# A change to a kernel

A Trainium2 kernel in raw Bass. Each change is traced through the code before it is run; then its result is given, and at the end why.

## The inputs

From the reference program:

~~~python
D_MODEL = 1024
BATCH = 1
SEQ = 512
DEPTH = 2
CHUNK = 64
D_FF = 2816
SSD_WIDTH = D_MODEL // 2
SSD_HEAD_DIM = 64
SSD_HEADS = SSD_WIDTH // SSD_HEAD_DIM
SSD_GROUPS = 2
SSD_STATE = 64
SSD_CONV = 4
SSD_CONV_DIM = SSD_WIDTH + 2 * SSD_GROUPS * SSD_STATE
HG_WIDTH = D_MODEL - SSD_WIDTH
HG_HEADS = 8
HG_VAL_HEAD = HG_WIDTH // HG_HEADS
HG_KEY_HEAD = 64
HG_KEY_DIM = HG_HEADS * HG_KEY_HEAD
HG_CHUNK = 16
D_MIX = SSD_WIDTH + HG_WIDTH
D_PROJ = SSD_WIDTH + SSD_CONV_DIM + SSD_HEADS + 2 * HG_KEY_DIM + 2 * HG_WIDTH
NORM_EPS = 1e-6
kernel_name = "hymba_ssd_hgrn2_macaron_trunk"
_drawn_inputs = setup_inputs
def setup_inputs(seed: int = 0) -> dict:
    key = jax.random.key(seed)
    ks = jax.random.split(key, 24)
    f32 = jnp.float32
    def nrm(k, shape, fan_in):
        return jax.random.normal(k, shape, f32) * (fan_in ** -0.5)
    def gain(k, shape):
        return 1.0 + 0.05 * jax.random.normal(k, shape, f32)
    u = jax.random.uniform(ks[11], (DEPTH, SSD_HEADS), f32)
    dt0 = jnp.exp(u * (jnp.log(0.1) - jnp.log(0.001)) + jnp.log(0.001))
    dt_bias = dt0 + jnp.log(-jnp.expm1(-dt0))
    return {
        "x": jax.random.normal(ks[0], (BATCH, SEQ, D_MODEL), f32),
        "ffn1_norm": gain(ks[1], (DEPTH, D_MODEL)),
        "ffn1_w_gate": nrm(ks[2], (DEPTH, D_MODEL, D_FF), D_MODEL),
        "ffn1_w_up": nrm(ks[3], (DEPTH, D_MODEL, D_FF), D_MODEL),
        "ffn1_w_down": nrm(ks[4], (DEPTH, D_FF, D_MODEL), D_FF),
        "mix_norm": gain(ks[5], (DEPTH, D_MODEL)),
        "w_in": nrm(ks[6], (DEPTH, D_MODEL, D_PROJ), D_MODEL),
        "ssd_conv_w": nrm(ks[7], (DEPTH, SSD_CONV, SSD_CONV_DIM), SSD_CONV),
        "ssd_conv_b": 0.02 * jax.random.normal(ks[8], (DEPTH, SSD_CONV_DIM), f32),
        "ssd_dt_bias": dt_bias,
        "ssd_a_log": jnp.log(jax.random.uniform(ks[9], (DEPTH, SSD_HEADS), f32, 1.0, 16.0)),
        "ssd_d": gain(ks[10], (DEPTH, SSD_HEADS)),
        "ssd_norm_w": gain(ks[12], (DEPTH, SSD_WIDTH)),
        "hg_lb_logits": 0.5 * jax.random.normal(ks[13], (DEPTH, HG_KEY_DIM), f32),
        "hg_norm_w": gain(ks[14], (DEPTH, HG_VAL_HEAD)),
        "w_out": nrm(ks[15], (DEPTH, D_MIX, D_MODEL), D_MIX),
        "ffn2_norm": gain(ks[16], (DEPTH, D_MODEL)),
        "ffn2_w_gate": nrm(ks[17], (DEPTH, D_MODEL, D_FF), D_MODEL),
        "ffn2_w_up": nrm(ks[18], (DEPTH, D_MODEL, D_FF), D_MODEL),
        "ffn2_w_down": nrm(ks[19], (DEPTH, D_FF, D_MODEL), D_FF),
        "final_norm": gain(ks[20], (D_MODEL,)),
    }
def setup_inputs(seed=0):
    import zlib
    import numpy as np
    out = dict(_drawn_inputs(seed))
    spreads = {}
    factors = {'ssd_conv_b': 2.851}
    for name, (base, spread) in spreads.items():
        noise = np.random.default_rng([zlib.crc32(name.encode()), seed]).standard_normal(out[name].shape)
        drawn = base * np.exp(spread * noise) if base else spread * noise
        out[name] = __import__('jax').numpy.asarray(drawn.astype(out[name].dtype))
    for name, factor in factors.items():
        out[name] = (out[name] * factor).astype(out[name].dtype)
    return out
~~~

## The kernel

This version passes the check below. Parts that the changes do not touch are left out, as marked.

~~~python
import numpy as np
import concourse.bass as bass
from concourse import mybir
from concourse.alu_op_type import AluOpType as ALU
from contextlib import ExitStack
F32 = mybir.dt.float32
F32R = mybir.dt.float32r
I32 = mybir.dt.int32
ACT = mybir.ActivationFunctionType
AX = mybir.AxisListType
P = 128
DEPTH = 2
T = 512
# ... lines 14 to 96 left out
def trunk_kernel(nc, x_cols, cols, first_norm, logits, lead, up1, dn1, mix, dt_in, up2, dn2, out):
    ctx = ExitStack()
    with ctx:
        def sb(name, shape, dt=F32, at=ctx):
            return at.enter_context(nc.sbuf_tensor(name, shape, dt))
        def ev(name, per=0, before=0, credit=0):
            return Event(ctx.enter_context(nc.semaphore(name)), per, before, credit)
# ... lines 104 to 116 left out
        ones = sb("ones", [P, 1])
# ... lines 118 to 136 left out
        sq = sb("sq", [P, T])
# ... lines 138 to 194 left out
        sqb = put("sqb", [P, T], 58)
# ... lines 196 to 204 left out
        ps = ctx.enter_context(nc.psum_tensor("ps", [P, 8, T], F32))
        def bank(i):
            return ps[:, i, :]
# ... lines 208 to 213 left out
        GROUP0 = (TC - 1) * P
# ... lines 215 to 246 left out
        dve_step = ctx.enter_context(nc.semaphore("dve_step"))
# ... lines 248 to 273 left out
        cb_masked = ev("cb_masked", 2)
        dt_tok = ev("dt_tok", 1)
        dist = ev("dist", 2 * NP)
        hexp = ev("hexp", 4 * NP)
        key_mul = ev("key_mul", 2 * NP)
        query_mul = ev("query_mul", 2 * NP)
        turned = ev("turned", NP)
        score = ev("score", 2 * NP)
        score_masked = ev("score_masked", 2 * NP)
        kd_tok = ev("kd_tok", NP)
        v_tok = ev("v_tok", TC)
        contrib = ev("contrib", NP)
        decay = ev("decay", 1)
        level = ev("level", 6 * NP)
        cleared = ev("cleared", 1)
        state = ev("state", NP)
        o_done = ev("o_done", NP)
        o_out = ev("o_out", 2 * NP)
        head_raw = ev("head_raw", 1)
        head_copied = ev("head_copied", 1)
        head_sum = ev("head_sum", 1)
        head_split = ev("head_split", 1)
        head_turned = ev("head_turned", 1)
        head_rows = ev("head_rows", 1)
        head_norm = ev("head_norm", 1)
        head_spread = ev("head_spread", NP)
        head_used = ev("head_used", NP)
        hg_y = ev("hg_y", NP)
        hg_high = ev("hg_high", NP)
        hg_low = ev("hg_low", NP)
        x_tok = ev("x_tok", NP)
        sums = ev("sums", 2 * NP)
        sums_exp = ev("sums_exp", 2 * NP)
        last_sums = ev("last_sums", 1)
        to_end = ev("to_end", 1)
        to_end_exp = ev("to_end_exp", 1)
        seg = ev("seg", 2 * NP * TC)
        seg_exp = ev("seg_exp", 2 * NP)
        xdt_made = ev("xdt_made", NP)
        xde_made = ev("xde_made", NP)
        lm_made = ev("lm_made", 2 * NP)
        cx_made = ev("cx_made", 2 * NP)
        s_contrib = ev("s_contrib", NP)
        s_state = ev("s_state", NP)
# ... lines 318 to 323 stand in the diff
        ssd_y = ev("ssd_y", NP)
        ssd_high = ev("ssd_high", NP)
        ssd_low = ev("ssd_low", NP)
        out_turned = ev("out_turned")
        out_act = ev("out_act")
        out_dve = ev("out_dve")
        block = ctx.enter_context(nc.Block())
        @block.sync
        def _(sp):
            for m in range(KD):
                sp.dma_start(x[:, m, :], x_cols[m]).then_inc(x_in[m].sem, 16)
                q, part = m % NS, slice(m // NS * LW, m // NS * LW + LW)
                sp.dma_start(raw[:, q, part], lead[0, q, :, part])\
                    .then_inc((full if m >= NS else lead_in)[q].sem, 16)
            with sp.Fori(0, DEPTH) as l:
                def load(w, q, dst, src):
                    sp.wait_ge(split.sem, split.upto(l, w - NS))
                    sp.dma_start(dst, src).then_inc(full[q].sem, 16)
                def ffn(wb, up, dn, i0):
                    with sp.Fori(0, UP_BLOCKS // NS - i0) as i:
                        for q in range(NS):
                            load(wb + NS * i0 + NS * i + q, q, raw[:, q, :], up[l, NS * i + q])
                    for m in range(KD):
                        for s, (j0, j1) in enumerate(DN_PIECES):
                            w = wb + UP_BLOCKS + 3 * m + s
                            load(w, w % NS, raw[:, w % NS, 0:(j1 - j0) * P], dn[l, m, :, j0 * P:j1 * P])
                ffn(0, up1, dn1, 1)
                for i, (n, k0, k1) in enumerate(PBLOCKS):
                    w = MIX0 + i
                    if n < 0:
                        load(w, w % NS, raw[:, w % NS, :], mix[l, mix_row(n, k0)])
                    else:
                        load(w, w % NS, raw[:, w % NS, 0:(k1 - k0) * P],
                             mix[l, mix_row(n), :, k0 * P:k1 * P])
                for m in range(KD):
                    w = OUT0 + m
                    load(w, w % NS, raw[:, w % NS, :], mix[l, MIX_ROWS + m])
                ffn(FFN2, up2, dn2, 0)
                for q in range(NS):
                    load(W + q, q, raw[:, q, :], lead[l + 1, q])
                sp.wait_ge(dt_w.sem, dt_w.upto(l, 0))
                sp.dma_start(dtw[:], dt_in[l + 1]).then_inc(dtw_in.sem, 16)
            for c in range(TC):
                sp.wait_ge(out_act.sem, c + 1)
# ... lines 368 to 372 left out
        def _(pool):
            def made(ins, n):
                ins.then_inc(consts.sem, 1)
                pool.wait_ge(consts.sem, n)
# ... lines 377 to 379 left out
            made(pool.memset(ones[:], 1.0), 3)
# ... lines 381 to 398 left out
        def _(act):
# ... lines 400 to 403 left out
            def squares(l, k):
                act.wait_ge(x_sum.sem, x_sum.upto(l, k - 1))
                act.activation(sq[:], x[:, k % KD, :], ACT.Square).then_inc(x_sq.sem, 1)
# ... lines 407 to 432 left out
            with act.Fori(0, DEPTH) as l:
# ... lines 434 to 464 left out
                        residual(l, k0 + m, par[:, gain0 + m:gain0 + m + 1], c == 1 and m == KD - 1)
                        hi(w + 2 + NS)
                act.wait_ge(par_set.sem, par_set.upto(l, 0))
                ffn(0, 0, 0, WN)
                def ready(e, k=0):
                    act.wait_ge(e.sem, e.upto(l, k))
                def do(e, out, in_, f, **kw):
                    act.activation(out, in_, f, **kw).then_inc(e.sem, 1)
                def do_tanh(kind, src):
                    i = TANHS.index(kind)
                    ready(tanh_used, i - 2)
                    do(tanh, th[:, i % 2, :], src, ACT.Tanh)
                def conv_src(t):
                    return {"B": bf[:], "C": cf[:]}[t] if isinstance(t, str) else xs[:, t % 2, :]
                def conv_start(t, n):
                    i = {"B": CONV_B, "C": CONV_C}.get(t, t)
                    ready(proj_out, n)
                    do(conv_first, conv_src(t), xr[:, 0:T], ACT.Identity,
                       scale=par[:, CW + 4 * i:CW + 4 * i + 1], bias=par[:, CB + i:CB + i + 1])
                def conv_tanh(t):
                    ready(conv, CONVS.index(t))
                    do_tanh(("cv", t), conv_src(t))
                def plain_tanh(kind, p):
                    ready(proj_out, AT[kind, p])
                    do_tanh((kind, p), g2[:, 0, :])
                def hg_exps(p):
                    ready(dist, 2 * p)
                    do(hexp, e2[p % 2][:], e1[p % 2][:], ACT.Exp, scale=-1.0)
                    do(hexp, e1[p % 2][:], e1[p % 2][:], ACT.Exp)
                    do(hexp, e3[p % 2][:], b[:, p, :], ACT.Exp)
                    ready(dist, 2 * p + 1)
                    do(hexp, e4[p % 2][:], e4[p % 2][:], ACT.Exp)
                def keys_copy(p):
                    ready(turned, p)
                    do(kd_tok, kdt[:, 0:TC - 1, :].rearrange("p c n -> p (c n)"), bank(3)[:, 0:T - P], ACT.Copy)
                def values_copy():
                    ready(blk, LAST_BLOCK[-1])
                    for c in range(TC):
                        do(v_tok, vt[:, c, :], bank(4 + c), ACT.Copy, scale=rt[:, c:c + 1])
                def hg_out(p):
                    ready(o_done, p)
                    do(o_out, km[:, p, :], bank(7), ACT.Square)
                    do(o_out, b[:, p, :], bank(7), ACT.Copy)
# ... lines 508 to 513 stand in the diff
                    for h in range(2):
                        k = 2 * p + h
                        ready(sums, k)
                        if p >= 1:
                            ready(s_state, p - 1)
                        do(sums_exp, eh[:, h, :], bank(4 + h), ACT.Exp)
                    if p == 0:
                        ready(head_raw)
                        do(head_copied, hsq[:], bank(7), ACT.Copy)
                    if p:
                        ready(y_done, p - 1)
                    for h in range(2):
                        k = 2 * p + h
                        for c in range(TC):
                            do(seg, lm[:, h, c * P:(c + 1) * P], in_tiles(bank(4 + h))[:, c, :], ACT.Relu,
                               scale=-1.0, bias=dts[:, 1, c, k:k + 1])
                    for h in range(2):
                        k = 2 * p + h
                        ready(seg, TC * k + TC - 1)
                        do(seg_exp, lm[:, h, :], lm[:, h, :], ACT.Exp, scale=-1.0)
                    if p:
                        ssd_sq(p - 1)
                def ssd_hi(p):
                    ready(ssd_y, p)
                    do(ssd_high, shi[:, p, :], y2[:, p % 3, :], ACT.Copy)
                def hg_hi(p):
                    ready(hg_y, p)
                    do(hg_high, ohi[:, p, :], b[:, p, :], ACT.Copy)
                def gate_log(p):
                    ready(f_gate, p)
                    act.activation(vt[:, p, :], km[:, p, :], ACT.Ln, bias=1.0)
                    do(f_log, b[:, p, :], km[:, p, :], ACT.Ln, scale=par[:, LB + p:LB + p + 1], bias=1.0)
                def gate_inverse(p):
                    ready(f_log, p)
                    do(f_inv, inv[p][:], vt[:, p, :], ACT.Exp, scale=-1.0)
                def chunk_decays():
                    def ends(j0, j1, step=1):
                        return b[:].rearrange("p a (c j i) -> p (a c) j i", j=CT, i=CH)[:, :, j0:j1:step, CH - 1]
                    ready(f_sum, NP - 1)
                    act.activation(dq[:, :, 1:CT], ends(0, CT - 1), ACT.Exp)
                    act.activation(dk[:, :, 0:CT - 1], ends(1, CT), ACT.Exp)
                    act.activation(df[0][:, :, 0:CT // 2 - 1], ends(1, CT // 2), ACT.Exp)
                    act.activation(df[1][:, :, 1:CT // 2], ends(CT // 2, CT - 1), ACT.Exp)
                    act.activation(f2[:, :, 0:CT:4], ends(1, CT, 4), ACT.Exp)
# ... lines 558 to 562 left out
                for n, (kind, pr) in enumerate(PROJ):
# ... lines 564 to 567 left out
                    if kind == "f":
                        ready(proj_out, n)
                        do(f_exp, km[:, pr, :], g2[:, pr % 2, :], ACT.Exp, scale=-1.0)
# ... lines 571 to 579 left out
                    if n in (AT["f", 1], AT["f", 3]):
                        gate_log(pr - 1)
                        if pr == 1:
                            ready(dt_exp)
                            do(dt_log, wend[:], wend[:], ACT.Ln, bias=1.0)
                        gate_log(pr)
# ... lines 586 to 602 left out
                    if kind == "q" and pr:
                        plain_tanh("q", pr)
# ... lines 605 to 622 left out
                    if kind == "xs":
                        conv_start(pr, n)
                        if pr == 1:
                            ready(head_turned)
                            do(head_rows, hrow[:], bank(6)[0:40, :], ACT.Copy)
                        conv_tanh(pr)
                    if kind == "z":
                        plain_tanh("z", pr)
                        if pr == 0:
                            hg_out(3)
                        ssd_exps(pr)
                    if n == AT["xs", 2]:
                        hg_hi(0)
                    if kind == "g" and pr:
                        plain_tanh("g", pr)
                        if pr == 2:
# ... lines 639 to 641 left out
                        hg_hi(pr)
# ... lines 643 to 659 left out
        def _(dve):
# ... lines 661 to 663 left out
            def rsqrt(e, rms, bk, at, n, scale):
                src, minus_half, tmp = (bank(bk)[:, at + i * n:at + i * n + n] for i in range(3))
                did(ts(minus_half, src, -0.5 * scale, -0.5 * EPS, ALU.mult, ALU.add))
                settle()
                did(ts(rms[:].bitcast(I32), minus_half.bitcast(I32), -0.5, MAGIC, ALU.mult, ALU.add))
                for step in range(3):
# ... lines 670 to 674 left out
                    ins = stt(rms[:], tmp, 1.5, rms[:], ALU.add, ALU.mult)
# ... lines 676 to 691 left out
            def sum_of_squares(l, k):
                m = k % KD
                dve.wait_ge(x_sq.sem, x_sq.upto(l, k))
                if m == 0:
                    dve.tensor_copy(acc[:], sq[:]).then_inc(x_sum.sem, 1)
                else:
                    dve.wait_ge(x_sum.sem, x_sum.upto(l, k - 1))
                    tt(acc[:], acc[:], sq[:], ALU.add).then_inc(x_sum.sem, 1)
# ... lines 700 to 709 left out
            did(tt(pick2[:], ident[0:40, 0:8], ident[0:40, 32:40], ALU.add))
            did(tt(sel[:], ident[:, 0:8], ident[:, 32:40], ALU.add))
            for i in (64, 96):
                settle()
                did(tt(sel[:], sel[:], ident[:, i:i + 8], ALU.add))
# ... lines 715 to 719 left out
            def first_sum(m):
                dve.wait_ge(x_sq.sem, m + 1)
                if m == 1:
                    tt(acc[:], sq8[:, 0, :], sq8[:, 1, :], ALU.add).then_inc(x_sum.sem, 1)
                elif m:
                    dve.wait_ge(x_sum.sem, m)
                    tt(acc[:], acc[:], sq8[:, m, :], ALU.add).then_inc(x_sum.sem, 1)
# ... lines 727 to 740 left out
            with dve.Fori(0, DEPTH) as l:
# ... lines 742 to 747 left out
                def ready(e, k=0):
                    dve.wait_ge(e.sem, e.upto(l, k))
                def made(e, ins):
                    ins.then_inc(e.sem, 1)
# ... lines 752 to 756 left out
                def gate_bounds():
                    did(ts(par[:, CW:SN], par[:, CW:SN], 0.5, None, ALU.mult))
                    did(ts(par[:, NEGA:NEGA + 8], par[:, NEGA:NEGA + 8], -1.0, None, ALU.mult))
                    did(tt(lt[:, 0, :], lg[:, 0, :], lg[:, 1, :], ALU.add))
# ... lines 761 to 765 left out
                    did(tt(lt[:, 2, :], lp[:, 0, :], lp[:, 1, :], ALU.add))
# ... lines 767 to 771 left out
                    did(ts(par[:, OLB:OLB + NP], par_all[:, l, LB:LB + NP], -1.0, 1.0, ALU.mult, ALU.add))
                def ffn(c, wb, k0, gain0):
# ... lines 774 to 800 left out
                    for m in range(KD):
                        def down(m):
                            ready(blk, wb + UP_BLOCKS + 3 * m + 2)
                            return stt(x[:, m, :], bank(DOWN + m % 2), 0.5, x[:, m, :], ALU.mult, ALU.add)
# ... lines 805 to 826 left out
                def silu(kind, half, dst, e=None):
                    i = TANHS.index(kind)
                    ready(tanh, i)
                    made(tanh_used, stt(dst, th[:, i % 2, :], 1.0, half, ALU.add, ALU.mult))
# ... lines 831 to 833 left out
                def log_gate(p):
# ... lines 835 to 837 left out
                    made(f_sum, dve.tensor_tensor_scan(b[:, p, :], keep16[:], b[:, p, :], 0.0,
                                                       ALU.mult, ALU.add))
# ... lines 840 to 846 left out
                def dt_first():
# ... lines 848 to 850 left out
                    did(tt(dts[:, 0], dts[:, 0], each_tile(par[:, DTB:DTB + 8]), ALU.add))
                    settle()
                    made(dt_abs, stt(wend[:], dts[:, 0], -1.0, dts[:, 0], ALU.mult, ALU.min))
                def dt_rest():
                    ready(dt_log)
                    did(stt(dts[:, 0], dts[:, 0], 0.0, wend[:], ALU.max, ALU.add))
# ... lines 857 to 864 left out
                def convolve(t):
                    dst = {"B": bf[:], "C": cf[:]}[t] if isinstance(t, str) else xs[:, t % 2, :]
                    i = {"B": CONV_B, "C": CONV_C}.get(t, t)
                    ready(conv_first, CONVS.index(t))
                    for k in range(1, 4):
                        if k > 1:
                            settle()
                        ins = stt(dst, xr[:, k:T + k], col(CW + 4 * i + k), dst, ALU.mult, ALU.add)
# ... lines 873 to 877 left out
                def conv_out(t):
                    dst = {"B": bf[:], "C": cf[:]}[t] if isinstance(t, str) else xs[:, t % 2, :]
                    silu(("cv", t), dst, dst)
# ... lines 881 to 910 left out
                def hg_tables():
# ... lines 912 to 914 left out
                    def products(dst, decays, firsts):
                        did(dve.tensor_tensor_scan(dst, decays, firsts, 0.0, ALU.mult, ALU.add))
# ... lines 917 to 924 left out
                def times(p, dst, src, table, cs, js, j=CT):
# ... lines 926 to 929 left out
                    made(level, tt(by_chunk(dst, j)[:, cs, js, :], by_chunk(src, j)[:, cs, js, :],
# ... lines 931 to 955 left out
                def hg_states(p):
                    ready(contrib, p)
                    did(dve.tensor_copy(hs[:, 0, :], bank(3)[:, 0:HALF]))
                    for c in range(1, TC - 1):
                        settle()
                        ins = stt(hs[:, c, :], hs[:, c - 1, :], dtile[:, TC * p + c:TC * p + c + 1],
                                  bank(3)[:, HALF * c:HALF * c + HALF], ALU.mult, ALU.add)
# ... lines 963 to 977 left out
                    ready(to_end_exp)
                    did(tt(wend[:], wend[:], dts[:, 0], ALU.mult))
                def ssd_inputs(p):
                    xtok = bank(3).rearrange("p (c h n) -> p c h n", c=TC, h=2)
                    ready(x_tok, p)
                    if p == 0:
                        settle()
                    made(xde_made, tt(xde[:].rearrange("p c (h n) -> p c h n", h=2), xtok,
                                      by_head(wend[:], p), ALU.mult))
                    if p:
                        ready(y_done, p - 1)
                    made(xdt_made, tt(xdt[:].rearrange("p c (h n) -> p c h n", h=2), xtok,
                                      by_head(dts[:, 0], p), ALU.mult))
                def ssd_main(p):
                    g = p // 2
                    gg = slice(HALF * g, HALF * g + HALF)
                    for h in range(2):
                        ready(sums_exp, 2 * p + h)
                        made(cx_made, tt(cx[gg, h, :], cf[gg, :], eh[gg, h, :], ALU.mult))
                    for h in range(2):
                        ready(seg_exp, 2 * p + h)
                        made(lm_made, tt(in_tiles(lm[:, h, :]), in_tiles(lm[:, h, :]), cbm[:, g], ALU.mult))
                def ssd_states(p):
                    g = p // 2
                    gg = slice(HALF * g, HALF * g + HALF)
                    ready(s_contrib, p)
                    did(dve.tensor_copy(st[gg, 1, :], bank(6)[gg, 0:P]))
                    for c in range(2, TC):
                        for h in range(2):
                            hh = slice(HALF * h, HALF * h + HALF)
                            if h == 0:
                                settle()
                            ins = stt(st[gg, c, hh], st[gg, c - 1, hh], eh[gg, h, c * P - P + P - 1:c * P - P + P],
                                      bank(6)[gg, (c - 1) * P + HALF * h:(c - 1) * P + HALF * h + HALF],
                                      ALU.mult, ALU.add)
                            if c == TC - 1 and h == 1:
                                made(s_state, ins)
                            else:
                                did(ins)
                def ssd_gate(p):
                    ready(y_done, p)
                    if p == 3:
                        ready(ssd_low, 0)
# ... lines 1021 to 1026 stand in the diff
                def ssd_norm(p):
                    ready(group_spread, p // 2)
                    made(ssd_y, stt(y2[:, p % 3, :], y2[:, p % 3, :], col(SN + p), bank(7), ALU.mult, ALU.mult))
                def ssd_lo(p):
                    ready(ssd_high, p)
                    made(ssd_low, tt(slo[:, p, :], y2[:, p % 3, :], shi[:, p, :].bitcast(F32), ALU.subtract))
                def head_parts():
                    by_head = rh[:].rearrange("p (c h) -> p c h", c=TC)
                    did(dve.memset(rhl[:].bitcast(F32).rearrange("p c m -> p (c m)"), 0.0))
                    did(dve.tensor_copy(hpick[:], pick2[:].bitcast(F32).unsqueeze(2).to_broadcast([40, 2 * NP, HALF])))
                    settle()
                    ready(head_norm)
                    did(dve.tensor_copy(rhl[:, :, 0:8], by_head))
                    settle()
                    made(head_split, tt(rhl[:, :, 32:40], by_head, rhl[:, :, 0:8].bitcast(F32), ALU.subtract))
                def hg_norm(p, bk):
                    ready(head_spread, p)
                    made(head_used, stt(b[:, p, :], b[:, p, :], col(HN), bank(bk), ALU.mult, ALU.mult))
                    ready(head_used, p)
                def hg_gate(p):
                    ready(tanh_used, TANHS.index(("g", p)))
                    made(hg_y, tt(b[:, p, :], b[:, p, :], gs[:, p % 2, :], ALU.mult))
                def hg_lo(p):
                    ready(hg_high, p)
                    if p == 3:
                        ready(group_sum, 1)
                    made(hg_low, tt(olo[p][:], b[:, p, :], ohi[:, p, :].bitcast(F32), ALU.subtract))
                did(dve.memset(xr[:, 0:3], 0.0))
                did(dve.memset(f2[:].rearrange("p a j -> p (a j)"), 1.0))
                did(dve.memset(dq[:, :, 0], 0.0))
                did(dve.memset(dk[:, :, CT - 1], 0.0))
                did(dve.memset(df[0][:, :, CT // 2 - 1], 0.0))
                did(dve.memset(df[1][:, :, 0], 0.0))
                did(ts(first8[:], keep16[:, 0:2 * NP * TC * CT:2], -1.0, 1.0, ALU.mult, ALU.add))
                did(ts(first4[:], keep16[:, 0:4 * NP * TC * CT // 2:4], -1.0, 1.0, ALU.mult, ALU.add))
                norm_copy(l, 1)
                settle()
                for n, (kind, pr) in enumerate(PROJ):
                    if n != AT["q", 0]:
                        evac(n)
                    if n == AT["f", 1]:
                        dt_first()
                    if n == AT["f", 2]:
                        dt_rest()
                        log_gate(0)
                        log_gate(1)
                    if kind == "f":
                        gate_bound(pr)
                    if n == AT["f", 3]:
                        hg_dist(0)
                        gate_key(0)
                        gate_key(1)
                        dt_out()
                        log_gate(2)
                        log_gate(3)
                        gate_key(2)
                        gate_key(3)
                        ends()
                    if n == AT["q", 0]:
                        evac(n)
                        hg_k(0)
                        hg_tables()
                        settle()
                        key_levels(0)
                        q_silu(0)
                        hg_q(0)
                        query_levels(0)
                        hg_dist(1)
                        hg_k(1)
                        ready(cleared)
                    if n in (AT["q", 1], AT["q", 2], AT["q", 3]):
                        q_silu(pr)
                        hg_mask(pr - 1)
                        hg_states(pr - 1)
                        hg_q(pr)
                        key_levels(pr)
                        query_levels(pr)
                    if kind in ("B", "C"):
                        p = 2 if kind == "B" else 3
                        hg_dist_first(p)
                        convolve(kind)
                        hg_dist_end(p)
                        conv_out(kind)
                        hg_k(p)
                    if n == AT["g", 0]:
                        ready(proj_out, n)
                        silu(("g", 0), g2[:, 0, :], gs[:, 0, :])
                        cb_mask()
                    if kind == "xs":
# ... lines 1116 to 1121 stand in the diff
                        conv_out(pr)
                        if pr == 2:
                            hg_norm(0, 3)
                            hg_gate(0)
# ... lines 1126 to 1136 stand in the diff
                            ssd_gate(pr - 1)
                        ssd_main(pr)
                        if pr == 0:
                            ready(head_sum)
                            rsqrt(head_norm, rh, 7, 0, TC * 8, 1.0 / HALF)
                            head_parts()
                    if n == AT["g", 1]:
                        ssd_states(3)
                        ready(proj_out, n)
                        silu(("g", 1), g2[:, 0, :], gs[:, 1, :])
                        hg_gate(1)
                        ssd_norm(0)
                        ssd_norm(1)
                        hg_norm(2, 3)
                        hg_norm(3, 4)
                        hg_lo(1)
                    if n == AT["g", 2]:
                        ready(proj_out, n)
                        silu(("g", 2), g2[:, 0, :], gs[:, 0, :])
                        ssd_lo(0)
# ... lines 1157 to 1162 stand in the diff
                group_rsqrt(1)
                hg_lo(3)
                ssd_norm(2)
                ssd_norm(3)
                ssd_lo(2)
                ssd_lo(3)
                for m in range(KD):
                    def mixed(m):
                        ready(blk, OUT0 + m)
                        return stt(x[:, m, :], bank(MIXED[m]), 1.0, x[:, m, :], ALU.mult, ALU.add)
                    residual(l, KD + m, col(WN + KD + m), mixed)
                ffn(1, FFN2, 2 * KD, WN + 2 * KD)
                assert own.n == DVE_STEPS, own.n
            own.base, own.n = ahead + DEPTH * DVE_STEPS, 0
            dve.wait_ge(last_log.sem, 1)
            minus_half, tmp = (bank(NORM)[:, i * TC:i * TC + TC] for i in (1, 2))
            did(ts(minus_half, bank(NORM)[:, 0:TC], -0.5 / D, -0.5 * EPS, ALU.mult, ALU.add))
            dve.wait_ge(last_exp.sem, 1)
            settle()
            did(tt(tmp, minus_half, rt[:], ALU.mult))
            settle()
            did(tt(tmp, tmp, rt[:], ALU.mult))
            settle()
            stt(rt[:], tmp, 1.5, rt[:], ALU.add, ALU.mult).then_inc(norm_rms.sem, 1)
            dve.wait_ge(norm_rms.sem, norm_rms.upto(DEPTH, 0))
            for c in range(TC):
                dve.wait_ge(out_turned.sem, OUT_BACK[c])
                dve.tensor_scalar(stage[:, c, T:2 * T], bank(OUT_BANKS[TC + c]), rt[:, c:c + 1], None,
                                  ALU.mult).then_inc(out_dve.sem, 1)
        @block.tensor
        def _(pe):
            mm = pe.matmul
            pe.wait_ge(consts.sem, 10)
            def products(dst, q, piece, moving, start, stop):
                s = slice(piece * P, piece * P + P)
                mh, ml = moving
                mm(dst, whi[:, q, s], mh, start=start, stop=False)
                mm(dst, whi[:, q, s], ml, start=False, stop=False)
                return mm(dst, wlo[:, q, s], mh, start=False, stop=stop)
            def norm_products(l, ph):
                pe.wait_ge(x_sum.sem, x_sum.upto(l, KD * ph - 1))
                for c in range(TC):
                    last = mm(bank(NORM)[:, c:c + 1], acc[:, c * P:(c + 1) * P], ones[:, 0:1],
                              start=True, stop=True)
                last.then_inc(norm_sum.sem, 1)
            def spread(e, dst, rms):
                for c in range(TC):
                    last = mm(dst[:, c * P:(c + 1) * P], rms[:, c:c + 1].to_broadcast([P, P]), ident[:],
# ... lines 1211 to 1217 left out
            with pe.Fori(0, DEPTH) as l:
                def ready(e, k=0):
                    pe.wait_ge(e.sem, e.upto(l, k))
# ... lines 1221 to 1286 left out
                def cols_of(c):
                    return slice(c * P, (c + 1) * P)
                def values(i, w):
                    q = w % NS
                    for c in range(TC):
                        for kk in range(2):
                            k = 2 * i + kk
                            rows = slice(kk * T, kk * T + T)
                            mm(bank(4 + c), hhi[:, k, cols_of(c)], whi[:, q, rows], start=k == 0, stop=False)
                            mm(bank(4 + c), hlo[:, k, cols_of(c)], whi[:, q, rows], start=False, stop=False)
                            last = mm(bank(4 + c), hhi[:, k, cols_of(c)], wlo[:, q, rows],
                                      start=False, stop=k == KD - 1)
                    last.then_inc(blk.sem, 1)
                def dt_products():
                    ready(dt_w)
                    for k in range(KD):
                        g = 32 * (k % 4)
                        last = mm(bank(7)[g:g + 32, :], wg[:, k, :], x[:, k, :], start=k < 4, stop=k >= 4)
                    last.then_inc(dt_raw.sem, 1)
                def dt_select():
                    ready(dt_copied)
                    for c in range(TC):
                        last = mm(bank(3)[:, c * 8:c * 8 + 8], dtq[:, cols_of(c)], sel[:], start=True, stop=True)
                    last.then_inc(dt_tokens.sem, 1)
                def dt_cumulate():
                    ready(dt_made)
                    mm(bank(3)[:, TC * 8:2 * TC * 8], causal[:], dts[:, 1].rearrange("p c h -> p (c h)"),
                       start=True, stop=True).then_inc(dt_sums.sem, 1)
                def chunk_ends():
                    ready(dt_tok)
                    mm(bank(3)[:, 2 * TC * 8:3 * TC * 8], ident[:, P - 1:P].to_broadcast([P, P]),
                       dts[:, 1].rearrange("p c h -> p (c h)"), start=True, stop=True).then_inc(last_sums.sem, 1)
                def sums_turn():
                    ready(to_end)
                    for c in range(TC):
                        last = mm(bank(3)[0:40, cols_of(c)], ahl[:, c, :].bitcast(F32), ident[:], start=True, stop=True)
                    last.then_inc(acb_turned.sem, 1)
                def b_turn():
                    ready(tanh_used, TANHS.index(("cv", "B")))
                    for c in range(TC):
                        last = pe.transpose(bank(4)[:, cols_of(c)], bf[:, cols_of(c)], ident[:])
                    last.then_inc(b_turned.sem, 1)
                def cb_products():
                    ready(tanh_used, TANHS.index(("cv", "C")))
                    ready(score_masked, 5)
                    for c in range(TC):
                        for g in range(2):
                            gg = slice(HALF * g, HALF * g + HALF)
                            last = mm(bank(5 + g)[:, cols_of(c)], bf[gg, cols_of(c)], cf[gg, cols_of(c)],
# ... lines 1336 to 1338 left out
                def hg_turn(p):
# ... lines 1340 to 1344 left out
                    for c in range(TC - 1):
                        last = pe.transpose(bank(3)[:, cols_of(c)], ks[:, cols_of(c)], ident[:])
# ... lines 1347 to 1355 left out
                def hg_tile_scores(p, c):
                    def scores(h, s0, t0, n, keys, queries):
                        c0 = c * P
                        hh = slice(HALF * h, HALF * h + HALF)
                        return mm(bank(5 + h)[s0:s0 + n, c0 + t0:c0 + t0 + n],
# ... lines 1361 to 1380 left out
                def hg_contribs(p):
                    ready(kd_tok, p)
                    for c in range(TC - 1):
                        for h in range(2):
                            hh = slice(HALF * h, HALF * h + HALF)
                            last = mm(bank(3)[hh, HALF * c:HALF * c + HALF], kdt[:, c, hh], value(p, c, h),
# ... lines 1387 to 1391 left out
                def hg_outs_inside(p):
# ... lines 1393 to 1395 left out
                    for c in range(TC):
                        for h in range(2):
                            hh = slice(HALF * h, HALF * h + HALF)
                            mm(bank(7)[hh, cols_of(c)], value(p, c, h), sm[:, p % 2, h, cols_of(c)],
# ... lines 1400 to 1403 left out
                def hg_outs_before(p):
                    for c in range(1, TC):
                        for h in range(2):
                            hh = slice(HALF * h, HALF * h + HALF)
                            last = mm(bank(7)[hh, cols_of(c)], hs[hh, c - 1, :], qs[hh, p % 2, cols_of(c)],
                                      start=False, stop=c == TC - 1, skip_group_check=True)
                    last.then_inc(o_done.sem, 1)
                def ssd_turn(p):
# ... lines 1412 to 1423 left out
                    for c in range(TC):
                        last = pe.transpose(bank(3)[:, cols_of(c)], xs[:, p % 2, cols_of(c)], ident[:])
                    last.then_inc(x_tok.sem, 1)
                    for h in range(2):
                        k = 2 * p + h
                        mm(bank(4 + h), pick2[:, k:k + 1].to_broadcast([40, P]), acbs[:],
                           start=True, stop=True).then_inc(sums.sem, 1)
                def ssd_contribs(p):
                    gg = slice(HALF * (p // 2), HALF * (p // 2) + HALF)
                    ready(xde_made, p)
                    if p:
                        ready(s_state, p - 1)
# ... lines 1436 to 1439 left out
                    for c in range(TC - 1):
                        last = mm(bank(6)[gg, cols_of(c)], bt[:, c, gg], xde[:, c, :], start=True, stop=True)
                    last.then_inc(s_contrib.sem, 1)
                def ssd_outs(p):
                    gg = slice(HALF * (p // 2), HALF * (p // 2) + HALF)
                    ready(s_state, p)
                    ready(lm_made, 2 * p + 1)
                    if p == 0:
                        ready(head_norm)
                    elif p < 3:
                        ready(y_gated, p - 1)
                    else:
                        ready(ssd_y, 1)
                    for c in range(TC):
                        for h in range(2):
                            hh = slice(HALF * h, HALF * h + HALF)
                            mm(bank(7)[hh, cols_of(c)], xdt[:, c, hh], lm[:, h, cols_of(c)],
                               start=c == 0, stop=False, skip_group_check=True)
                    for c in range(1, TC):
                        for h in range(2):
                            hh = slice(HALF * h, HALF * h + HALF)
                            last = mm(bank(7)[hh, cols_of(c)], st[gg, c, hh], cx[gg, h, cols_of(c)],
                                      start=False, stop=c == TC - 1, skip_group_check=True)
                    last.then_inc(y_done.sem, 1)
                def head_sums():
                    ready(o_out, 2 * NP - 1)
                    for p in range(NP):
                        last = mm(bank(7)[32 * p:32 * p + 8, :], headsum[:, 8 * p:8 * p + 8], km[:, p, :],
                                  start=True, stop=True)
                    last.then_inc(head_raw.sem, 1)
                def head_select():
                    ready(head_copied)
                    for c in range(TC):
                        last = mm(bank(7)[:, 8 * c:8 * c + 8], hsq[:, cols_of(c)], sel[:], start=True, stop=True)
                    last.then_inc(head_sum.sem, 1)
                def head_turn():
                    ready(head_split)
                    ready(s_state, 0)
                    for c in range(TC):
                        last = mm(bank(6)[0:40, cols_of(c)], rhl[:, c, :].bitcast(F32), ident[:], start=True, stop=True)
                    last.then_inc(head_turned.sem, 1)
                def head_spreads(p, bk):
                    ready(head_rows)
                    ready(xde_made, min(p + 1, 3))
                    ready(xdt_made, min(p + 1, 3))
                    ready(seg, TC * 2 * (min(p + 1, 3) + 1) - 1)
# ... lines 1486 to 1497 stand in the diff
                    ready(y_gated, 2 + g)
                    spread(group_spread, bank(7), rg)
                for i, (n, k0, k1) in enumerate(PBLOCKS):
                    w = MIX0 + i
                    ready(split, w)
                    if n < 0:
                        values(k0 // 2, w)
                        if k0 == 0:
                            chunk_ends()
                        if k0 == 4:
                            sums_turn()
                        if k1 == KD:
                            hg_turn(0)
                        continue
                    if k0 == 0:
                        ready(proj_out, n - 3)
                    for k in range(k0, k1):
                        norm_steps(1, n, k)
                        if k == KD - 1 and n in SCORES:
                            hg_scores_ready(SCORES.index(n))
                        if k == KD - 1 and n in OUTS:
                            hg_outs_before_ready(OUTS.index(n))
                        if k == KD - 1 and n == AT["g", 0]:
                            ready(b_tok)
                        if k == 3 and n == AT["xs", 1]:
                            head_select()
                        if k == 5 and n == AT["z", 1]:
                            head_turn()
                        last = products(bank(n % 3), w % NS, k - k0, h_tile(k), k == 0, k == KD - 1)
                    last.then_inc(blk.sem, 1)
                    if k1 < KD:
                        continue
                    if n in SCORES:
                        hg_scores(SCORES.index(n))
                        hg_contribs(SCORES.index(n))
                    if n in OUTS:
                        hg_outs(OUTS.index(n))
                    if n in TURNS:
                        hg_turn(TURNS.index(n))
                    if n == AT["C", 0]:
                        b_turn()
                    if n == AT["g", 0]:
                        cb_products()
                    if n == AT["f", 0]:
                        dt_products()
                    if n == AT["f", 1]:
# ... lines 1544 to 1555 stand in the diff
                        head_sums()
                    if n == 15:
                        head_spreads(0, 3)
                    if n == 17:
                        head_spreads(1, 3)
                    if n == 19:
                        head_spreads(2, 3)
                        head_spreads(3, 4)
                        group_spreads(0)
                SOON, LATE = (0, 1, 4, 5, 6), (7, 2, 3)
                def out_products(m, ks):
                    w = OUT0 + m
                    for k in ks:
                        if m == 0:
                            if k < NP:
                                ready(ssd_low, k)
                            else:
                                ready(hg_low, k - NP)
                        moving = ((shi[:, k, :], slo[:, k, :]) if k < NP
                                  else (ohi[:, k - NP, :], olo[k - NP][:]))
                        last = products(bank(MIXED[m]), w % NS, k, moving, k == SOON[0], k == LATE[-1])
                    return last
                ready(head_used, 3)
                for m in range(4):
                    ready(split, OUT0 + m)
                    if m >= 2:
                        ready(proj_out, NPROJ - 2)
                    out_products(m, SOON)
                    if m == 0:
                        group_sums(1)
                    if m == 2:
                        group_spreads(1)
                for m in range(4):
                    out_products(m, LATE).then_inc(blk.sem, 1)
                for m in range(4, KD):
                    ready(split, OUT0 + m)
                    if m < 6:
                        ready(x_tile, KD + m - 4)
                    out_products(m, SOON)
                    out_products(m, LATE).then_inc(blk.sem, 1)
                ffn(1, FFN2)
            def turn(i, tiles):
                half, c = OUT_PIECES[i]
                for m in tiles:
                    j = m - half * (KD // 2)
                    last = mm(bank(OUT_BANKS[i])[:, j * P:(j + 1) * P], x[:, m, c * P:(c + 1) * P], gain_diag(m),
# ... lines 1602 to 1668 left out
~~~

## The check

Each version is built for the chip and then run in the instruction-level simulator with its race detector on. The run must end, and the outputs must be finite and agree with the reference within bounds. A version can fail by a data race, a semaphore race, a deadlock, NaN or inf, wrong values, a read of memory that it has not written, or a refusal by the build. The simulator fills memory that was never written with NaN and refuses most reads of bytes that still belong to an earlier tile.

## Change 1, to the kernel above

~~~diff
--- before.py
+++ after.py
@@ -318,6 +318,7 @@
         y_done = ev("y_done", NP)
         y_gated = ev("y_gated", NP)
         y_sq = ev("y_sq", NP)
+        y_added = ev("y_added", 2)
         group_sum = ev("group_sum", 2)
         group_norm = ev("group_norm", 2)
         group_spread = ev("group_spread", 2)
@@ -508,6 +509,8 @@
                 def ssd_sq(p):
                     ready(y_gated, p)
                     if p == 2:
+                        ready(y_added, 0)
+                    if p == 3:
                         ready(group_sum, 0)
                     do(y_sq, sqb[:] if p % 2 else sq[:], y2[:, p % 3, :], ACT.Square)
                 def ssd_exps(p):
@@ -1021,6 +1024,9 @@
                     did(stt(y2[:, p % 3, :], xs[:, p % 2, :], col(DC + p), bank(7), ALU.mult, ALU.add))
                     settle()
                     made(y_gated, tt(y2[:, p % 3, :], y2[:, p % 3, :], zs[:, p % 2, :], ALU.mult))
+                def group_add(g):
+                    ready(y_sq, 2 * g + 1)
+                    made(y_added, tt(sqb[:], sqb[:], sq[:], ALU.add))
                 def group_rsqrt(g):
                     ready(group_sum, g)
                     rsqrt(group_norm, rg, 6, GROUP0, TC, 1.0 / (SSD_W // 2))
@@ -1116,6 +1122,8 @@
                         if pr == 0:
                             hg_mask(3)
                             hg_states(3)
+                        if pr == 3:
+                            group_add(0)
                         if pr:
                             ssd_states(pr - 1)
                         convolve(pr)
@@ -1126,11 +1134,12 @@
                             hg_lo(0)
                         if pr == 3:
                             hg_norm(1, 3)
-                            group_rsqrt(0)
                     if kind == "z":
                         ready(proj_out, n)
                         if pr == 0:
                             end_weights()
+                        if pr == 3:
+                            group_rsqrt(0)
                         ssd_inputs(pr)
                         silu(("z", pr), g2[:, 0, :], zs[:, pr % 2, :])
                         if pr:
@@ -1157,6 +1166,7 @@
                         ssd_lo(1)
                         ssd_gate(3)
                         hg_gate(2)
+                        group_add(1)
                         hg_lo(2)
                 silu(("g", 3), g2[:, 0, :], gs[:, 1, :])
                 hg_gate(3)
@@ -1486,12 +1496,11 @@
                     mm(bank(bk), hpick[:, 2 * p:2 * p + 2, :].rearrange("r h m -> r (h m)"), hrow[:],
                        start=True, stop=True).then_inc(head_spread.sem, 1)
                 def group_sums(g):
-                    ready(y_sq, 2 * g + 1)
+                    ready(y_added, g)
                     ready(s_state, 2 * g + 1)
                     for c in range(TC):
-                        dst = bank(6)[:, GROUP0 + c:GROUP0 + c + 1]
-                        mm(dst, sq[:, cols_of(c)], ones[:, 0:1], start=True, stop=False)
-                        last = mm(dst, sqb[:, cols_of(c)], ones[:, 0:1], start=False, stop=True)
+                        last = mm(bank(6)[:, GROUP0 + c:GROUP0 + c + 1], sqb[:, cols_of(c)], ones[:, 0:1],
+                                  start=True, stop=True)
                     last.then_inc(group_sum.sem, 1)
                 def group_spreads(g):
                     ready(group_norm, g)
@@ -1544,12 +1553,12 @@
                         dt_select()
                     if n == AT["f", 3]:
                         dt_cumulate()
+                    if n == 18:
+                        group_sums(0)
                     if n in (14, 16, 18, 20):
                         ssd_outs((n - 14) // 2)
                     if n in (12, 14, 16, 18):
                         ssd_turn((n - 12) // 2)
-                    if n == 17:
-                        group_sums(0)
                     if n in (13, 15, 17, 19):
                         ssd_contribs((n - 13) // 2)
                     if n == AT["z", 0]:
~~~

### Trace

1. Hunks, in order.
- New event `y_added` (2 per layer).
- ACT `ssd_sq`: p=2 (writes `sq`) now waits `y_added` 0; p=3 (writes `sqb`) waits `group_sum` 0.
- DVE gains `group_add(g)`: `sqb = sqb + sq`, after `y_sq` 2g+1.
- `group_add(0)` is called in the xs 3 branch, before `ssd_states(2)`.
- `group_rsqrt(0)` (bank 6, columns from GROUP0) moves from the end of xs 3 to z 3, before `ssd_inputs(3)`.
- `group_add(1)` is called in g 2, after `hg_gate(2)`.
- PE `group_sums(g)`: waits `y_added` g and keeps `s_state` 2g+1; one matmul per c on `sqb` into bank 6, columns 384..387.
- PE call of `group_sums(0)` moves from n=17, before `ssd_contribs(2)`, to n=18, before `ssd_outs(2)`.

2. Order of projections. The PE lists give `ssd_turn` at 12, 14, 16, 18, `ssd_contribs` at 13, 15, 17, 19, and `ssd_outs` at 14, 16, 18, 20. The z and xs branches on DVE consume these, so z p is n=12+2p and xs p is n=11+2p. Thus xs 3 is 17, z 3 is 18 and g 1 is 19. The PROJ list itself is left out, but this is the reading that the waits fit.

3. Can `group_add(0)` block for ever? It waits `y_sq` 1. ACT makes that at the end of `ssd_exps(2)`, which needs `s_state` 1 (DVE, xs 2), `y_done` 1 (PE, n=16) and `y_gated` 1 (DVE, `ssd_gate(1)` in z 2). Each comes before xs 3 on DVE, so no cycle arises there.

4. Can the pair `ssd_sq(2)`/`ssd_sq(3)` block? `ssd_sq(2)` ends `ssd_exps(3)` and needs `y_added` 0 from xs 3 and `y_gated` 2 from z 3. In z 3, DVE first runs `group_rsqrt(0)`, waiting on `group_sum` 0. PE reaches that at n=18 once `y_added` 0 and `s_state` 1 hold, both signalled earlier. `ssd_exps(3)` also waits for `s_state` 2, made in xs 3. Progress continues. The ACT call of `ssd_sq(3)` is left out; it needs `y_gated` 3 and `group_sum` 0. `group_add(1)` follows `ssd_gate(3)` and `hg_gate(2)` on DVE, so neither input to the ACT work printed there sits behind it.

5. Overwrites of `sq` and `sqb`. `sq`: squares 0, read by `group_add(0)`, which increments `y_added`; then squares 2 wait `y_added` 0. `sqb`: squares 1, the add in place, PE read ending in `group_sum` 0, then squares 3 behind `ready(group_sum, 0)`. `group_add(1)` waits `y_sq` 3, so it follows that read as well. At the next residual, `squares` writes `sq` again only after later DVE results, which stand behind `group_add(1)`'s completion on that queue. The operands are two fp32 SBUF tiles at partition 0, and the in-place add is elementwise. The sum is the same: (sq+sqb)·ones replaces two accumulated products, and `start=True, stop=True` is a complete group.

6. Counting. `made` increments only its own event, so `own.n` keeps its total; `group_rsqrt` is only moved. `y_added` is raised twice per trip, matching per=2. The total number of semaphores cannot be formed from the printed lines; one more is a small growth.

7. Bank 6 around the moved `group_sums(0)`. Who uses bank 6 near n=17 and 18?
- PE n=17, `ssd_contribs(2)`: writes `bank(6)[64:128, 0:384]`, then increments `s_contrib` for p=2.
- DVE xs 3, `ssd_states(2)`: `ready(s_contrib, 2)`, copies `bank(6)[gg, 0:P]`, then four `stt` for c=2,3 and h=0,1 read columns 128..383; the last raises `s_state` 2.
- PE n=18, `group_sums(0)`: writes `bank(6)[:, 384+c]` on all 128 partitions.

Columns are disjoint, but bank and quadrants 2 and 3 are shared. The Trainium skill (PSUM page) says a TensorE write and a VectorE read on one bank and quadrant at the same time collide even at disjoint columns, and must be semaphore-guarded by bank.

8. Is there a wait that places `group_sums(0)` after `ssd_states(2)`? Its own waits are `ready(y_added, 0)` and `ready(s_state, 2 * g + 1)`, which for g=0 is `s_state` 1. `group_add(0)` stands in front of `ssd_states(2)` on DVE, so `y_added` 0 says nothing about the reads; it in fact releases PE just as DVE turns to them. `s_state` 1 is from xs 2. In the old placement, the same wait sufficed: contribs(2) had not been issued, so states(2) could not be reading.

9. Can something earlier on PE supply the order? Between contribs(2) and the moved call: `head_spreads(1, 3)` waits `head_rows`, `xde_made` 2, `xdt_made` 2 and `seg` of pair 2, all made in z 2 or before; lines behind it are left out. Then the z 3 blocks wait `split` and `ready(proj_out, 15)`. None names `s_state` 2. The first PE wait that does is `ready(s_state, p)` in `ssd_outs(2)`, placed directly after `group_sums(0)`. ACT offers no path either: `ssd_exps(3)`, waiting `s_state` 2, needs the z 3 product evacuated first. Whether a split wait carries an order from DVE is in omitted lines, though splits run ahead of the products.

10. The reverse order is also not forced: `ssd_states(2)` waits only `s_contrib` 2, never `group_sum` 0. So the pair is unordered both ways. On timing, DVE has the whole z 3 product stretch to finish, so actual overlap may be rare, but nothing guarantees it.

11. Is the second group affected? `group_sums(1)` waits `s_state` 3, and contribs(3) is the last user, so its reads are finished. `group_rsqrt(0)` writes bank 6 in z 3 while PE may go on to `ssd_outs(2)` (bank 7) and `ssd_turn(3)` (banks 3 to 5). `ssd_contribs(3)` waits `xde_made` 3, raised in `ssd_inputs(3)` after the rsqrt. `group_spreads(0)` waits `group_norm` 0. These places hold.

12. Weighing. Deadlock, values and buffer reuse come out sound. The remaining fault is the stale `s_state` 1 wait: after the move, PE writes to bank 6 stand unordered against DVE reads of it in `ssd_states(2)`. The forecast is a data race of the PSUM bank kind; the doubt is whether an omitted wait or the detector's granularity hides it.

Verdict before the run: it fails with a data race (chance of passing: 25 in 100).

### Result

The version failed with a data race.

~~~text
PsumBankConflict: PSUM bank conflict (core 0): PE WRITE(ps) and the earlier DVE READ(ps) both use PSUM bank 6, partitions 64-95, and nothing orders them: the earlier instruction is DVE instruction #397 and engine PE is only synchronized with DVE instructions through #394.
Prior Instruction I-3481 : DVE TensorScalarPtr out=[dt.float32@st_103_set+33088:[[512, 64], [1, 64]]] in=[dt.float32@st_103_set+32960:[[512, 64], [1, 64]], dt.float32@u2_set+66303:[[1024, 64], [1, 1]], dt.float32@ps_set+265408:[[4096, 64], [1, 64]]] op0=AluOpType.mult reverse0=False op1=AluOpType.add reverse1=False apply_transpose=False is_tensor_scalar_addr=False is_scalar_tensor_tensor=True is_tensor_tensor_scan=False negate_second_output=False  update:S[dve_step]++1
Current Instruction I-6131 :  PE Matmult wait:S[s_state]>=R[PE_tmp_5357] out=[dt.float32@ps_set+3456:[[4096, 128], [1, 1]]] in=[dt.float32@ones_set:[[1, 128], [1, 1]], dt.float32@sqb_105_set:[[512, 128], [1, 128]]] start_tensor_calc=True stop_tensor_calc=True tile_size=(128, 128) tile_position=(0, 0) 
~~~

## Trying a fix

Step 8 found this fault. Matmult I-6131 writes bank 6 at ps+3456, column 384, after waiting only for `s_state` 1. DVE #397 is the c=2, h=1 `stt` of `ssd_states(2)`, reading columns 192 to 255 on partitions 64-95 among others. PE's knowledge ends at #394; the wait must name `s_state` 2.

~~~diff
--- before.py
+++ after.py
@@ -1498,5 +1498,5 @@
                 def group_sums(g):
                     ready(y_added, g)
-                    ready(s_state, 2 * g + 1)
+                    ready(s_state, 2 + g)
                     for c in range(TC):
                         last = mm(bank(6)[:, GROUP0 + c:GROUP0 + c + 1], sqb[:, cols_of(c)], ones[:, 0:1],
~~~

`s_state` 2 is raised by the last `stt` of `ssd_states(2)`, so every read of bank 6 there ends before `group_sums(0)` writes. Its contributions come from n=17, ahead on PE, and `ssd_outs(2)` demands the same count next, so no new cycle arises. Group 1 still waits for `s_state` 3. The added semaphore, and likely the unprinted place of `ssd_sq(3)` against `group_add(1)`, remain the risks, since the race report could hide a later fault; they look moderate. Chance of passing: 86 in 100.

The patched version passed the check.

The run confirms that no reported conflict or deadlock remains in the simulator, likely placing `ssd_sq(3)` safely; the patched version was not run on a chip. The patch cures the fault and gives up only the overlap of `group_sums(0)` with `ssd_states(2)`. The cause's "after waiting only for `s_state` 1" is false: `ready(y_added, g)` stands before it. No other printed place needs mending.

## Why change 1 failed

The rule is the Trainium skill's PSUM page: guard by bank × quadrant, since TensorE writes collide with VectorE reads even at disjoint columns. Before the change the same wait stood ahead of `ssd_contribs(2)` on PE, whose later `s_contrib` 2 released `ssd_states(2)`. By that page, an overlap on the chip raises `PSUM_COLLISION` and the colliding read mostly gets wrong data; this version was not run on a chip.

The trace in hindsight. The forecast was right, and by the real cause. Steps 7 and 8 decided it, and both hold. One clause of step 9 is false: no lines of `head_spreads` are left out, since its `mm` stands in the printed kernel directly after `ready(seg, ...)`. Step 9 did rest partly on lines that are left out, namely the body of `norm_steps` and what the `split` waits carry; the message settles that none of them orders PE past DVE #394. Step 2 inferred the numbering of PROJ, whose list is not printed. The doubt in step 12 about the detector's granularity is settled too: it reports the bank and partitions 64-95, although the columns are disjoint. The pass of the patched version bears out that the index of that one wait was what was missing.

To carry over. When a PE write is moved past another PE step that uses the same PSUM bank, recheck the index of every kept wait against the DVE and ACT accesses of that bank that the passed step releases, by bank and quadrant rather than by column.
